# Encoder trunk: two attention branches, output projection and gated feed-forward block

A Trainium2 kernel in Tile, and a series of changes to it. Each change is traced through the code, then its result is given.

The kernel takes 1280 tokens, 256 of a prompt and 1024 of samples, through normalised projections, two attention branches, an output projection and a gated feed-forward block. Operands are split into an F32R high and low part, and `mm3` adds high by high, high by low and low by high in PSUM. In `attend` the scores go to an `S0` or `S1` tile, VectorE takes the row maximum, ScalarE the exponential with its sum, and TensorE transposes the weights and multiplies them by V. In the later part `out_proj` runs tile by tile while callbacks in `between` insert the transposes of neighbouring tiles, and the feed-forward products then accumulate in M0 and M1 banks. Pools with a fixed number of slots per tag hold the tiles, and the scheduler's tracked reads, writes and slot releases order the engines.

## The inputs

The reference program's inputs, by name, type and shape:

~~~text
x_prompt: float32 [1, 256, 1024]
x_sample: float32 [1, 1024, 1024]
attn_norm_g: float32 [1, 1024]
w_in: float32 [1, 1024, 2208]
q_norm_g: float32 [1, 384]
kv_norm_g: float32 [1, 256]
w_uq: float32 [1, 384, 768]
w_ukv: float32 [1, 256, 1024]
na_rpb: float32 [1, 8, 15, 31]
mla_out_g: float32 [1, 512]
na_out_g: float32 [1, 512]
w_o: float32 [1, 1024, 1024]
ffn_norm_g: float32 [1, 1024]
w_gate: float32 [1, 1024, 2816]
w_up: float32 [1, 1024, 2816]
w_down: float32 [1, 2816, 1024]
final_norm_g: float32 [1024]
~~~

## The kernel

This version passes the check below. Parts that the changes do not touch are left out, as marked.

~~~python
import math
from contextlib import ExitStack
from functools import partial
import numpy as np
import concourse.bass as bass
import concourse.tile as tile
from concourse import mybir
from concourse.masks import make_identity
from concourse._compat import with_exitstack
F32 = mybir.dt.float32
F32R = mybir.dt.float32r
AF = mybir.ActivationFunctionType
ALU = mybir.AluOpType
AX = mybir.AxisListType
PSUM = bass.MemoryType.PSUM
P = 128
D = 1024
NTOK_P, NTOK_S = 256, 1024
NTOK = NTOK_P + NTOK_S
NT = NTOK // P
KC = D // P
QR, KVR, RD = 384, 256, 32
CW = QR + KVR + RD
HEADS = 8
PAIRS = HEADS // 2
DH = 64
DFF = 2816
NF = DFF // P
EPS = 1e-6
NEG = -1e30
QSCALE = 96 ** -0.5
NSCALE = 0.125
CHUNKS = ((0, 256), (256, 512), (768, 512))
@with_exitstack
def encoder_trunk(ctx: ExitStack, tc: tile.TileContext, x_tm, x_T, g_attn, w_c, w_v, w_qk,
# ... lines 36 to 47 left out
    def pool(name, bufs=1, side=None, space=None):
        kw = {"reuse_waits": "tile"}
        if side:
            kw["side"] = side
        if space:
            kw["space"] = space
        return tc.alloc_tile_pool(name=name, bufs=bufs, **kw)
    def load(out, in_):
        nc.sync.dma_start(out=out, in_=in_)
    def store(out, in_):
        nc.scalar.dma_start(out=out, in_=in_)
    def store_p(out, in_):
        nc.gpsimd.dma_start(out=out, in_=in_)
    def store_r(out, in_):
        nc.scalar.dma_start(out=out.bitcast(F32), in_=in_.bitcast(F32))
    def load_r(out, in_):
        nc.sync.dma_start(out=out.bitcast(F32), in_=in_.bitcast(F32))
    const = pool("const")
    ctx.enter_context(tc.manual_schedule(engines={mybir.EngineType.SP}))
    ident = const.tile([P, P], F32, name="ident")
    make_identity(nc, ident)
    ones = const.tile([P, P], F32, name="ones")
    nc.vector.memset(ones, 1.0)
    mhalf = const.tile([P, 2], F32, name="mhalf")
    nc.vector.memset(mhalf, -0.5)
    def rstd_of(out, ss, n):
        w = out.shape[1]
        nc.gpsimd.tensor_scalar(out=out, in0=ss, scalar1=1.0 / n, scalar2=EPS,
                                op0=ALU.mult, op1=ALU.add)
        return nc.gpsimd.tensor_tensor(out=out, in0=out, in1=mhalf[:, 0:w], op=ALU.pow).ins
    def split_w(hi, lo, raw):
        nc.gpsimd.tensor_scalar(out=hi, in0=raw, scalar1=1.0, scalar2=1.0, op0=ALU.mult,
                                op1=ALU.mult)
        return nc.gpsimd.tensor_tensor(out=lo, in0=raw, in1=hi, op=ALU.subtract).ins
    def split_ps(hi, lo, ps):
        i = nc.scalar.copy(out=hi, in_=ps)
        nc.vector.tensor_sub(out=lo, in0=ps, in1=hi)
        return i.ins
    def split_ps_scaled(hi, lo, ps, s):
        nc.scalar.activation(hi, ps, AF.Copy, scale=s)
        nc.vector.scalar_tensor_tensor(out=lo, in0=ps, scalar=s, in1=hi,
                                       op0=ALU.mult, op1=ALU.subtract)
    def mm3(out, sh, sl, mh, ml, first, last, onto=False):
        kw = {"skip_group_check": True} if onto else {}
        nc.tensor.matmul(out, lhsT=sh, rhs=mh, start=first, stop=False, **kw)
        nc.tensor.matmul(out, lhsT=sh, rhs=ml, start=False, stop=False, **kw)
        return nc.tensor.matmul(out, lhsT=sl, rhs=mh, start=False, stop=last, **kw).ins
    p1 = pool("p1")
    hT_h = p1.tile([P, KC, NTOK], F32R, name="hT_h")
    hT_l = p1.tile([P, KC, NTOK], F32R, name="hT_l")
# ... lines 98 to 102 left out
    ga = p1.tile([P, KC], F32, name="ga")
    gq_b = ra.tile([P, QR + KVR], F32, name="gq_b")
    ck = ra.tile([P, NT, RD], F32, name="ck")
    sk = ra.tile([P, NT, RD], F32, name="sk")
    wr = ra.tile([P, 2, 3, 256], F32R, name="wr")
    wc, step, rrs = [], {}, {}
    HOLD = {(0, 768): (9, 1), (1, 0): (7, 3), (1, 256): (9, 3), (1, 768): (9, 2)}
    NU = 5
    def split_g(h, l, raw, kc):
        i = nc.scalar.activation(h, raw, AF.Copy, scale=ga[:, kc:kc + 1])
        nc.vector.scalar_tensor_tensor(out=l, in0=raw, scalar=ga[:, kc:kc + 1], in1=h,
                                       op0=ALU.mult, op1=ALU.subtract)
        return i.ins
    def load_wc(kc):
        nm = {0: "wqk_raw", 1: "wqk_h", 2: "wqk_l", 3: "wqk_h", 4: "wqk_l", 7: "wqk_raw"}.get(kc)
        raw = (rb.tile([P, KC, P], F32, name=nm, bufs=1 if nm == "wqk_raw" else 2)
               .rearrange("p a b -> p (a b)")[:, 0:CW] if nm else
               rx.tile([P, CW], F32, name="wc_raw", bufs=2))
        h = ra.tile([P, CW], F32R, name=f"wc_h{kc}")
        l = ra.tile([P, CW], F32R, name=f"wc_l{kc}")
# ... lines 123 to 128 left out
    def split_x(t, xT, ks=slice(0, KC)):
        sl = (slice(None), ks, slice(t * P, (t + 1) * P))
        nc.scalar.copy(out=hT_h[sl], in_=xT[:, ks])
        nc.vector.tensor_sub(out=hT_l[sl], in0=xT[:, ks], in1=hT_h[sl])
    def load_part(t, a, b):
        load(xu[t][:, a:b], x_T[t, :, a:b])
        split_x(t, xu[t], slice(a, b))
    def load_x(t):
        x = rx.tile([P, D], F32, name="x", bufs=2)
        load(x, x_tm[t * P:(t + 1) * P, :])
        return x
    def rms_x(x):
        ss = ra.tile([P, 1], F32, name="ssx", bufs=2)
        nc.scalar.activation(x, x, AF.Square, accum_out=ss)
        r = ra.tile([P, 1], F32, name="rx", bufs=4)
        rstd_of(r, ss, D)
        return r
    def scale_x(t, xT, r):
        rm = ra.tile([P, P], F32, name="r_m", bufs=2)
        nc.gpsimd.tensor_scalar(out=rm, in0=ones, scalar1=r, scalar2=1.0, op0=ALU.mult,
                                op1=ALU.mult)
        rr = px.tile([P, P], F32, name="rr")
# ... lines 151 to 153 left out
    def load_tile(t):
        xT = rx.tile([P, KC, P], F32, name="xT", bufs=3)
        load(xT, x_T[t])
        return xT, load_x(t)
    def norm_tile(t, xT, x):
        scale_x(t, xT, rms_x(x))
    def latents(t, r0=None):
        ts_ = slice(t * P, (t + 1) * P)
        pq = pa.tile([P, 512], F32, name="lat", bufs=4)[:, 0:QR]
        pk = pa.tile([P, 512], F32, name="lat", bufs=4)[:, 0:KVR + RD]
# ... lines 164 to 168 left out
        ss = ra.tile([P, 2], F32, name="ssc", bufs=2)
        r = ra.tile([P, 2], F32, name="rc", bufs=2)
        c = ra.tile([P, CW], F32, name="c", bufs=2)
        junk = ra.tile([P, QR], F32, name="junk")
        kr = c[:, QR + KVR:]
        t2 = ra.tile([P, RD], F32, name="kr_t", bufs=2)
# ... lines 175 to 197 left out
        stg = ra.tile([P, 2, 6, P], F32R, name="stg", bufs=2)
        last = t == NT - 1
        tq = pa.tile([P, 4, P], F32, name="lat" if last else "trc", bufs=4 if last else 1)
# ... lines 201 to 203 left out
        tk = (pa if t + 3 >= NT else px).tile([P, 4, P], F32, name="lat" if last else "trc",
# ... lines 205 to 213 left out
    def load_wr():
        raw = (rb.tile([P, KC, P], F32, name="wqk_raw").rearrange("p a b -> p (a b)")
               [:, 0:768].rearrange("p (c n) -> p c n", c=3))
        load(raw, w_qr)
        split_w(wr[:, 0], wr[:, 1], raw)
    def rope_q(t, stg):
        ts_ = slice(t * P, (t + 1) * P)
        last = t >= NT - 2
        bank = pa.tile([P, 512], F32, name="lat" if last else "pr", bufs=4 if last else 1)
# ... lines 223 to 227 left out
        t1 = ra.tile([P, HEADS, RD], F32, name="qr1", bufs=2)
        t2 = ra.tile([P, HEADS, RD], F32, name="qr2", bufs=2)
# ... lines 230 to 240 left out
        sr = ra.tile([P, 2, 2, P], F32R, name="sr", bufs=2)
# ... lines 242 to 244 left out
    xu = [rx.tile([P, KC, P], F32, name="xT", bufs=3) for _ in range(3)]
# ... lines 246 to 257 left out
    for t in (3, 4):
        xu.append(rb.tile([P, KC, P], F32, name="wqk_h", bufs=2))
# ... lines 260 to 288 left out
    def qk_weights(i):
        raw = rb.tile([P, KC, P], F32, name="wqk_raw")
        load(raw, w_qk[i])
        wh = rb.tile([P, KC, P], F32R, name="wqk_h", bufs=2)
        wl = rb.tile([P, KC, P], F32R, name="wqk_l", bufs=2)
# ... lines 294 to 298 left out
    def qk_ftile(i, chunks=CHUNKS):
# ... lines 300 to 302 left out
        if i not in qk:
            qk[i] = ([dst.tile([P, NTOK], F32R, name=f"{nm}{x}") for x in "ab"] +
                     [dst.tile([P, NTOK], F32R, name="kl") if nm == "k" else None])
        ab, kl = qk[i][0:2], qk[i][2]
        for c0, cn in chunks:
            o = pj.tile([P, 512], F32, name="pj", bufs=2)[:, 0:cn]
# ... lines 309 to 341 left out
    V = rV.tile([P, NT, 512], F32, name="V")
    rv = pool("rv", side="right")
    wv = []
    for kc in range(KC):
        raw = rv.tile([P, 512], F32, name="wv_raw", bufs=8)
        load(raw, w_v[kc])
        h = rv.tile([P, 512], F32R, name=f"wv_h{kc}")
        l = rv.tile([P, 512], F32R, name=f"wv_l{kc}")
        step["wv", kc] = split_g(h, l, raw, kc)
        wv.append((h, l))
    for t in range(NT):
        ts_ = slice(t * P, (t + 1) * P)
        pv = pb.tile([P, 512], F32, name="na_t", bufs=2)
# ... lines 355 to 362 left out
    mi_s = rcm.tile([P, 2, 384], F32, name="mi_s")
    mp_s = rcm.tile([P, 2, 256], F32, name="mp_s")
    load(mi_s[:, 0], m_int)
    load(mi_s[:, 1], m_edge)
    qz = [[rcm.tile([P, P], F32R, name=f"qz{hh}{n}") for n in range(2)] for hh in range(2)]
# ... lines 368 to 371 left out
    def na_bias(p):
        g = rcm.tile([P, 16, 2, 24], F32, name="g_s")
# ... lines 374 to 378 left out
        if p < PAIRS - 1:
            bs = rc.tile([P, 2, 2, 384], F32, name="b_s")
            bs = [bs[:, hh] for hh in range(2)]
            bp = rc.tile([P, 2, 2, 256], F32, name="b_p")
        else:
            bs = [rb.tile([P, KC, P], F32, name="wqk_h", bufs=2).rearrange("p a b -> p (a b)")
                  [:, 0:768].rearrange("p (e n) -> p e n", e=2) for _ in range(2)]
            bp = rb.tile([P, 2, 2, 256], F32, name="wqk_raw")
# ... lines 387 to 395 left out
        gp = rcm.tile([P, 2, 4, 2, 64], F32, name="g_p")
# ... lines 397 to 410 left out
    def na_pair(p, bs, bp):
# ... lines 412 to 414 left out
        if last:
            out = rc.tile([P, 2, 2, 384], F32, name="b_s").rearrange("p a b c -> p (a b c)")
            out = out[:, 0:10 * P].rearrange("p (u a b) -> p u a b", u=10, a=2)
        for n_unit, (kind, j) in enumerate(units):
# ... lines 419 to 427 left out
            l = rc.tile([P, 2], F32, name="na_l", bufs=3)
            nm = rc.tile([P, 2], F32, name="na_m", bufs=3)
            o = pb.tile([P, 2, DH], F32, name="na_o", bufs=2)
            for hh in range(2):
                hs = slice(64 * hh, 64 * hh + 64)
                s = pb.tile([P, 384], F32, name="na_s", bufs=2)[:, 0:n]
# ... lines 434 to 451 left out
                sb = rc.tile([P, 384], F32, name="na_sb", bufs=4)[:, 0:n]
# ... lines 453 to 457 left out
                tp = pb.tile([P, 384], F32, name="na_t", bufs=2)[:, 0:n]
                for i in range(len(kts)):
                    nc.tensor.transpose(tp[:, i * P:(i + 1) * P], sb[:, i * P:(i + 1) * P], ident)
                pt = rc.tile([P, 384], F32, name="na_pt", bufs=3)[:, 0:n]
# ... lines 462 to 471 left out
            r = rc.tile([P, 2], F32, name="na_r", bufs=3)
            nc.vector.reciprocal(r, l)
            bt = out[:, n_unit] if last else rc.tile([P, 2, DH], F32, name="na_b", bufs=4)
# ... lines 475 to 510 left out
    k_slot = [[rslot["k" + x].tile([P, 2, 1024], F32R, name=f"mk{i}{x}") for i in range(2)]
              for x in "eo"]
    q_slot = [[rslot["q" + x].tile([P, 2, 512], F32R, name=f"mq{i}{x}") for i in range(2)]
              for x in "ABC"]
    qp_slot = [rslot["qp"].tile([P, 2, 256], F32R, name=f"mqp{i}") for i in range(2)]
    kp_slot = [rslot["kp"].tile([P, 2, 256], F32R, name=f"mkp{i}") for i in range(2)]
# ... lines 517 to 521 left out
    def s_tile():
        i = forced.pop(0) if forced else 1 - s_count[0]
        s_count[0] = i
        return (pp2[0], ppb)[i].tile([P, 1024], F32, name=f"S{i}")
    def as_banks(fn, after=()):
        pp2[0].release()
        h = pool("pph", space=PSUM, side="right")
        r = fn(lambda: h.tile([P, 512], F32, name="SH", bufs=2))
        h.release()
        pp2[0] = pool("ppa", space=PSUM, side="right")
        forced[:] = after
        return r
    def small_w(src, n):
        raw = lw.tile([P, 512], F32, name="w2_raw", bufs=2)
        rv_ = raw[:, 0:n * P].rearrange("p (a b) -> p a b", b=P)
        load(rv_, src)
        w = lw.tile([P, 2, 3, P], F32R, name="w2", bufs=3)
        split_w(w[:, 0, 0:n], w[:, 1, 0:n], rv_)
        return w
    cT = [[None] * 5 for _ in range(2)]
    def load_cT(a, b, s):
        x = lc.tile([P, b - a, NTOK], F32R, name=f"cT{s}{a}")
        load_r(x, cT_d[s, a:b].rearrange("c p t -> p c t"))
        for c in range(a, b):
            cT[s][c] = x[:, c - a]
    vt, wv2 = {}, []
    def make_V():
        for t in list(range(2, NT)) + [0, 1]:
            ts_ = slice(t * P, (t + 1) * P)
            pv = pp.tile([P, 512], F32, name="o", bufs=2)
            for c in range(2):
                mm3(pv, cT[0][3 + c][:, ts_], cT[1][3 + c][:, ts_], wv2[c][:, 0], wv2[c][:, 1],
                    c == 0, c == 1)
            v = rslot[f"lv{t % 2}"].tile([P, HEADS, 2, DH], F32R, name=f"v{t}")
            split_ps(v[:, :, 0], v[:, :, 1], pv.rearrange("p (h d) -> p h d", d=DH))
            vt[t] = v
        for i in range(2):
            for x in (q_slot[1][i], q_slot[2][i]):
                zero_spare(x, i)
    def zero_spare(x, i):
        rows = x[96:128] if i == 0 else x[0:32]
        for s in range(2):
            for a in range(0, x.shape[-1], min(512, x.shape[-1])):
                nc.gpsimd.memset(rows[:, s, a:a + min(512, x.shape[-1])].bitcast(F32), 0.0)
    def q_tile(p, i, ch):
        x = qp_slot[i] if ch == 0 else q_slot[(2 * p + ch - 1) % 3][i]
        r0, hrow = 64 - 32 * i, 32 * ((2 * p + i) % 4)
        a, n = CHUNKS[ch]
        load_r(x[r0:r0 + 32],
               rope_d[p // 2, :, hrow:hrow + 32, a:a + n].rearrange("s p t -> p s t"))
        return x
    def k_tile(p, i, ch):
        x = kp_slot[i] if ch == 0 else k_slot[p % 2][i]
        r0 = 64 - 32 * i
        a, n = ((0, 256), (256, 1024))[ch]
        if p < 2 and (ch == 1 or p == 0):
            load_r(x[r0:r0 + 32], kr_d[:, :, a:a + n].rearrange("s p t -> p s t"))
            zero_spare(x, i)
        return x
    def put_q(x, i, ps):
        rs = slice(64 * i, 64 * i + 64)
        split_ps_scaled(x[rs, 0], x[rs, 1], ps[rs], QSCALE)
    def passes(outs, w, c0, nk):
        for k in range(nk):
            for n, (i, m) in enumerate(((0, 0), (0, 1), (1, 0))):
                for o, a, w_ in outs:
                    nc.tensor.matmul(o, lhsT=w[:, i, k], rhs=cT[m][c0 + k][:, a:a + w_],
                                     start=k == 0 and n == 0, stop=k == nk - 1 and n == 2)
    def project(w, c0, nk, bank, a, n):
        ps = bank()[:, 0:n]
        passes([(ps, a, n)], w, c0, nk)
        return ps
    def split_k(K, ch, o, n, ps):
        for i in range(2):
            rs = slice(64 * i, 64 * i + 64)
            nc.scalar.copy(out=K[i][ch][rs, 0, o:o + n], in_=ps[rs])
        for i in range(2):
            rs = slice(64 * i, 64 * i + 64)
            nc.vector.tensor_sub(out=K[i][ch][rs, 1, o:o + n], in0=ps[rs],
                                 in1=K[i][ch][rs, 0, o:o + n])
    def project_first():
        wk = small_w(w_k[0], 2)
        for s in range(2):
            load_cT(3, 5, s)
        wq = small_w(w_qn[0], 3)
        K = [[k_tile(0, i, ch) for ch in range(2)] for i in range(2)]
        for s in range(2):
            load_cT(0, 3, s)
        for c in range(2):
            raw = lw.tile([P, 512], F32, name="w2_raw", bufs=2)
            load(raw, w_uv[c])
            wt = q_slot[2][c]
            split_w(wt[:, 0], wt[:, 1], raw)
            wv2.append(wt)
        Q = [[q_tile(0, i, ch) for ch in range(2)] for i in range(2)]
        for i in range(2):
            for x in (q_slot[0][i], qp_slot[i]):
                zero_spare(x, i)
        def held(n):
            return tc.issue_after(step["na", PAIRS - 1, (0, 2, 5, 7)[n]])
        def body(bank):
            for o in (0, 512):
                with held(o // 512):
                    ps = project(wk, 3, 2, bank, 256 + o, 512)
                split_k(K, 1, o, 512, ps)
            with held(2):
                ps = project(wq, 0, 3, bank, 256, 512)
            for i in range(2):
                put_q(Q[i][1], i, ps)
            ps = bank()
            with held(3):
                passes([(ps[:, 0:256], 0, 256)], wk, 3, 2)
                passes([(ps[:, 256:512], 0, 256)], wq, 0, 3)
            split_k(K, 0, 0, 256, ps[:, 0:256])
            for i in range(2):
                put_q(Q[i][0], i, ps[:, 256:512])
        as_banks(body)
        forced[:] = (0,)
        return Q, K, wq
    cur = project_first()
    def small_bank():
        return pp.tile([P, 512], F32, name="o", bufs=2)
    def project_pair(p):
        wq = small_w(w_qn[p], 3)
        wk = small_w(w_k[p], 2)
        K = [[k_tile(p, i, ch) for ch in range(2)] for i in range(2)]
        Q = [[q_tile(p, i, ch) for ch in range(2)] for i in range(2)]
        def body(bank):
            for ch, o, a, n, place in ((1, 0, 256, 512, bank), (1, 512, 768, 512, bank),
                                       (0, 0, 0, 256, small_bank)):
                split_k(K, ch, o, n, project(wk, 3, 2, place, a, n))
            ps = project(wq, 0, 3, bank, 256, 512)
            for i in range(2):
                put_q(Q[i][1], i, ps)
            ps = project(wq, 0, 3, small_bank, 0, 256)
            for i in range(2):
                put_q(Q[i][0], i, ps)
        as_banks(body, (1, 1))
        return Q, K, wq
    def project_rest(p, Q, wq):
        for i in range(2):
            Q[i].append(q_tile(p, i, 2))
        def body(bank):
            ps = project(wq, 0, 3, bank, 768, 512)
            for i in range(2):
                put_q(Q[i][2], i, ps)
        as_banks(body, (0,))
    def attend(p, Q, K, c_lo, c_hi, sample, between=None):
        ntok = NTOK_S if sample else NTOK_P
        base = NTOK_P if sample else 0
        nkt = ntok // P
        step = min(512, ntok)
        ngrp = max(1, nkt // 4)
        gk = nkt // ngrp
        for c in range(c_lo, c_hi):
            for i in range(2):
                q = Q[i][1 + c // 2] if sample else Q[i][0]
                k = K[i][1] if sample else K[i][0]
                q0 = (c % 2) * 256
                l = p2.tile([P, 2], F32, name="ml", bufs=3)
                nm = p2.tile([P, 2], F32, name="mm", bufs=3)
                if sample:
                    pt = [[rp.tile([P, 4, 256], F32R, name="PT", bufs=6) for _ in range(ngrp)]
                          for _ in range(2)]
                else:
                    both = rp.tile([P, 2, 2, 256], F32R, name="PT", bufs=6)
                    pt = [[both[:, 0]], [both[:, 1]]]
                for u in range(2):
                    us = slice(u * P, (u + 1) * P)
                    qs = slice(q0 + u * P, q0 + (u + 1) * P)
                    S = s_tile()[:, 0:ntok]
                    for a in range(0, ntok, step):
                        mm3(S[:, a:a + step], q[:, 0, qs], q[:, 1, qs],
                            k[:, 0, a:a + step], k[:, 1, a:a + step], True, True)
                    nc.vector.reduce_max(out=nm[:, u:u + 1], in_=S, axis=AX.X, negate=True)
                    ex = p2.tile([P, 1024], F32, name="ex", bufs=2)[:, 0:ntok]
                    nc.scalar.activation(ex, S, AF.Exp, bias=nm[:, u:u + 1], scale=1.0,
                                         accum_out=l[:, u:u + 1])
                    for g in range(ngrp):
                        tp = pp.tile([P, 4, P], F32, name="tp", bufs=2)[:, 0:gk]
                        for j in range(gk):
                            kt = g * gk + j
                            nc.tensor.transpose(tp[:, j], ex[:, kt * P:(kt + 1) * P], ident)
                        split_ps(pt[0][g][:, :, us], pt[1][g][:, :, us], tp)
                if between is not None:
                    between()
                    between = None
                oT = pp.tile([P, 512], F32, name="o", bufs=2)[:, 0:256]
                for s in range(2):
                    for kt in range(nkt):
                        vv = vt[base // P + kt][:, 2 * p + i].rearrange("p s d -> p (s d)")
                        g, j = kt // gk, kt % gk
                        nc.tensor.matmul(oT, lhsT=vv, rhs=pt[s][g][:, j],
                                         start=kt == 0 and s == 0,
                                         stop=kt == nkt - 1 and s == 1)
                os_ = p2.tile([P, 256], F32, name="os", bufs=2)
                nc.scalar.copy(out=os_, in_=oT)
                op = pp.tile([P, 512], F32, name="o", bufs=2)[:, 0:256]
                for u in range(2):
                    us = slice(u * P, (u + 1) * P)
                    last_os[0] = nc.tensor.transpose(op[:, us], os_[:, us], ident).ins
                ob = p2.tile([P, 2, 2, DH], F32, name="ob", bufs=2)
                nc.scalar.copy(out=ob.rearrange("p u s d -> p (u s d)"), in_=op)
                r = p2.tile([P, 2], F32, name="mr", bufs=3)
                nc.vector.reciprocal(r, l)
                nc.gpsimd.tensor_tensor(out=ob[:, :, 0], in0=ob[:, :, 0], in1=ob[:, :, 1],
                                        op=ALU.add)
                if i == 0:
                    at = p2.tile([P, 2, P], F32, name="at", bufs=2)
                nc.gpsimd.tensor_tensor(out=at[:, :, i * DH:(i + 1) * DH], in0=ob[:, :, 0],
                                        in1=r.unsqueeze(2).to_broadcast([P, 2, DH]),
                                        op=ALU.mult)
            row = base + c * 256
            store(a_d[row:row + 256, p * P:(p + 1) * P].rearrange("(u t) f -> t u f", u=2), at)
    for p in range(PAIRS):
        attend(p, cur[0], cur[1], 0, 1, True, make_V if p == 0 else None)
        if p == 0:
            project_rest(0, cur[0], cur[2])
        attend(p, cur[0], cur[1], 0, 1, False)
        nxt = project_pair(p + 1) if p + 1 < PAIRS else None
        attend(p, cur[0], cur[1], 1, 2, True)
        if nxt:
            project_rest(p + 1, nxt[0], nxt[2])
        attend(p, cur[0], cur[1], 2, 4, True)
        cur = nxt
    for x in reversed(lstack):
# ... lines 748 to 751 left out
    NQ = NTOK // 2
    XC = 428
    XN = (XC, XC, NTOK - 2 * XC)
# ... lines 755 to 757 left out
    SE_t = rS.tile([P, 10 * 2 * XC], F32R, name="SE")
    SE = SE_t.rearrange("p (n s c t) -> p n s c t", n=5,
                                                               s=2, c=2)
    st = rS.tile([P, 2, 2, XC], F32, name="st")
    S = {n: (SE[:, i, 0], SE[:, i, 1]) for i, n in enumerate((9, 13, 17, 3, 2))}
    X = {(k, j): rX.tile([P, 2, XC], F32, name=f"x{k}{j}") for k in range(4) for j in range(3)}
    X["14"], X["16"] = st[:, 0], st[:, 1]
    raw = rY.tile([P, 2, 8, 256], F32, name="wraw")
    ring = [rY.tile([P, 2, 2, 256], F32R, name=f"wr{n}") for n in range(2)]
    tmp = [rY.tile([P, 2, 256], F32, name="wt0")]
# ... lines 768 to 772 left out
    gm = rw.tile([P, KC], F32, name="gm")
    gf = rm.tile([P, KC], F32, name="gf")
    load(gm, g_mix)
    wo = []
    def load_wo(n, pl, nm):
        raws = pl.tile([P, 2, D], F32, name=nm)
        for j in range(2):
            kc, raw = 2 * n + j, raws[:, j]
            load(raw, w_o[kc])
            nc.gpsimd.tensor_scalar(out=raw, in0=raw, scalar1=gm[:, kc:kc + 1], scalar2=1.0,
                                    op0=ALU.mult, op1=ALU.mult)
            wt = rw.tile([P, 2, D], F32R, name=f"wo{kc}")
            split_w(wt[:, 0], wt[:, 1], raw)
            wo.append(wt)
    mixed = [None]
    def mix_in(t):
        ts_ = slice(t * P, (t + 1) * P)
        mx = rm.tile([P, D], F32, name="m", bufs=3)
        load(mx[:, 0:512], a_d[ts_, :])
        load(mx[:, 512:], b_d[ts_, :])
        if t == 0:
            junk[0] = rm.tile([P, D], F32, name="m", bufs=3)[:, 0:512]
        ss = rm.tile([P, 2], F32, name="ssm", bufs=2)
        r = rm.tile([P, 2], F32, name="rm", bufs=2)
        for i in range(2):
            nc.scalar.activation(junk[t > 1], mx[:, i * 512:(i + 1) * 512], AF.Square,
                                 accum_out=ss[:, i:i + 1])
        rstd_of(r, ss, 512)
        for i in range(2):
            hs = slice(i * 512, (i + 1) * 512)
            mixed[0] = nc.gpsimd.tensor_scalar(out=mx[:, hs], in0=mx[:, hs],
                                               scalar1=r[:, i:i + 1], scalar2=1.0,
                                               op0=ALU.mult, op1=ALU.mult).ins
        return mx
    def mix_T(t, mn):
        mT = (rt1 if t % 2 else rt0).tile([P, 2, KC, P], F32R, name=f"mT{t % 2}")
        def half(q):
            tr = po.tile([P, 4, P], F32, name="trm", bufs=1)
            for i in range(4):
                kc = 4 * q + i
                nc.tensor.transpose(tr[:, i], mn[:, kc * P:(kc + 1) * P], ident)
            hi, lo = mT[:, 0, 4 * q:4 * q + 4], mT[:, 1, 4 * q:4 * q + 4]
            last_split[0] = nc.scalar.copy(out=hi, in_=tr).ins
            last_low[0] = nc.vector.tensor_sub(out=lo, in0=tr, in1=hi).ins
        return mT, half
    last_low = [None]
    def load_x(t):
        x = rxm.tile([P, D], F32, name="x", bufs=2)
        load(x, x_tm[t * P:(t + 1) * P, :])
        return x
    def out_proj(t, mT, x, between):
        ps = {}
        order = [(hf, kc) for hf in range(2) for kc in range(KC)]
        if t == NT - 1:
            order = [(hf, kc) for kc in (4, 0, 1, 5, 2, 3, 6, 7) for hf in range(2)]
        count_ = [0, 0]
        for at, (hf, kc) in enumerate(order):
            hs = slice(hf * 512, (hf + 1) * 512)
            if hf not in ps:
                ps[hf] = po.tile([P, 512], F32, name="po", bufs=2)
            with ExitStack() as es:
                if t == 0 and hf:
                    es.enter_context(tc.issue_after(last_os[0]))
                last = mm3(ps[hf], mT[:, 0, kc], mT[:, 1, kc], wo[kc][:, 0, hs],
                           wo[kc][:, 1, hs], count_[hf] == 0, count_[hf] == KC - 1)
            count_[hf] += 1
            if count_[hf] == KC:
                added[0] = nc.vector.tensor_add(out=x[:, hs], in0=ps[hf], in1=x[:, hs]).ins
            if at in between:
                between[at]()
        return last
    normed, added = [None], [None]
    def ffn_in(t, x):
        h2 = rm.tile([P, D], F32, name="m", bufs=3)
        ss = rm.tile([P, 1], F32, name="ssh", bufs=2)
        r = rm.tile([P, 1], F32, name="rh", bufs=2)
        nc.scalar.activation(h2, x, AF.Square, accum_out=ss)
        store(xm_d[t], x)
        normed[0] = rstd_of(r, ss, D)
        scaled[0] = nc.vector.tensor_scalar(out=h2, in0=x, scalar1=r, scalar2=1.0, op0=ALU.mult,
                                            op1=ALU.mult).ins
        cuts, a = [], t * P
        while a < (t + 1) * P:
# ... lines 856 to 859 left out
        def half(q):
            tr = po.tile([P, 4, P], F32, name="trm" if t >= NT - 2 and q else "trh", bufs=1)
            for i in range(4):
                kc = 4 * q + i
                tp = nc.tensor.transpose(tr[:, i], h2[:, kc * P:(kc + 1) * P], ident)
            for j, to, of in cuts:
                if q == 0:
                    for k in range(2):
                        ev[0] = nc.vector.tensor_mul(
                            out=X[k, j][:, :, to], in0=tr[:, 2 * k:2 * k + 2, of],
                            in1=gf[:, 2 * k:2 * k + 2].unsqueeze(2).to_broadcast(
                                [P, 2, of.stop - of.start])).ins
                else:
                    for i in range(4):
                        nc.scalar.activation(X[2 + i // 2, j][:, i % 2, to], tr[:, i, of],
                                             AF.Copy, scale=gf[:, 4 + i:5 + i])
            return tp.ins
        return half
    ev, scaled = [None], [None]
    def put_S(n, raw_, negate=False):
        h, l = S[n]
        if negate:
# ... lines 882 to 889 left out
    ADD, SUB = ALU.add, ALU.subtract
    def sums(eng, cs, *steps):
        for o, a, op, b in steps:
            for c in (0, 1) if halves_[0] else (slice(0, 2),):
                eng.tensor_tensor(out=X[o][:, c, cs], in0=X[a][:, c, cs], in1=X[b][:, c, cs], op=op)
    FULL = slice(0, XC)
    dve, gps = nc.vector, nc.gpsimd
    def add_(o, a, op, b):
        return lambda: sums(dve, FULL, (o, a, op, b))
    def put_(n, at):
        return lambda: put_S(n, X[at])
    FIRST = (add_((1, 0), (1, 0), SUB, (0, 0)), put_(3, (1, 0)), add_((2, 0), (3, 0), SUB, (2, 0)),
             add_((2, 0), (2, 0), ADD, (1, 0)), put_(9, (2, 0)), add_((3, 0), (3, 0), SUB, (0, 0)),
             put_(2, (3, 0)))
    SECOND = (put_(13, (0, 1)), add_((2, 1), (3, 1), SUB, (2, 1)), add_((2, 1), (2, 1), SUB, (2, 0)),
              add_((3, 0), (3, 1), SUB, (3, 0)), put_(17, (2, 1)), add_("14", (2, 1), ADD, (1, 1)),
              add_((0, 1), (0, 1), SUB, (3, 0)), add_((1, 1), (1, 1), SUB, (3, 0)))
    def third_2(eng, cs):
        sums(eng, cs, ((1, 0), (1, 2), SUB, (1, 0)), ("16", (2, 1), ADD, (1, 2)),
             ((2, 0), (1, 2), SUB, (2, 0)), ((2, 0), (2, 0), SUB, (2, 2)),
             ((2, 2), (2, 2), SUB, "16"), ((1, 2), (3, 2), SUB, (1, 0)),
             ((3, 1), (2, 0), ADD, (3, 1)),
             ((3, 2), (2, 0), ADD, (3, 2)))
    def cast_w(hi, lo, raw_, eng=None):
        i0 = nc.scalar.copy(out=hi, in_=raw_)
        cast[0] = i0.ins
        i1 = (eng or nc.gpsimd).tensor_tensor(out=lo, in0=raw_, in1=hi, op=SUB)
        return i0.ins, i1.ins
    cast = [None]
    def sum_w(o, a, op, b, eng=None):
        (eng or nc.gpsimd).tensor_tensor(out=o, in0=a, in1=b, op=op)
    src = (w_gate, w_up)
    def load_raw(fp, i):
        load(raw[:, i], src[i][fp])
    pm = [pool("pm0", space=PSUM)]
    for n, (pl, nm) in enumerate(((rw, "wo4"), (rw, "wo5"), (rw, "wo6"), (rt0, "mT0"))):
        load_wo(n, pl, nm)
    junk = [None, pm[0].tile([P, 512], F32, name="M0", bufs=4)]
    cur, half = mix_T(0, mix_in(0))
    half(0)
    half(1)
    load(gf, g_ffn)
    ahead = mix_in(1)
    def B(k, i=slice(0, 2)):
        return raw[:, i, k]
# ... lines 935 to 962 left out
    JOBS = {4: (None, None, FIRST[0]), 5: FIRST[1:4], 6: FIRST[4:7], 7: (None, None, SECOND[0]),
            8: SECOND[1:4] + SECOND[5:6]}
    def behind_now(ins, job):
        if job:
            with tc.issue_after(ins):
                job()
    pe_order = ExitStack()
    last_half = None
    for t in range(NT):
# ... lines 972 to 991 left out
        if t == NT - 1:
            with tc.issue_after(scaled[0]):
                for job in SECOND[4:5] + SECOND[6:]:
                    job()
        between = {}
        if t + 1 < NT:
            nxt, half_m = mix_T(t + 1, ahead)
            def second_m(half_m=half_m, jobs=jobs):
                half_m(1)
                behind_now(last_low[0], jobs[0])
            between[1] = lambda: half_m(0)
            between[5] = second_m
        if t:
            def first_h(half=last_half, jobs=jobs):
                half(0)
                behind_now(ev[0], jobs[2])
                if t == 8:
                    behind_now(ev[0], jobs[3])
            between[9 if t < 9 else 8] = first_h
            between[12 if t < 9 else 11] = lambda half=last_half: half(1)
        if t < NT - 1:
            between[7] = lambda jobs=jobs: behind_now(added[0], jobs[1])
        out_proj(t, cur, x, between)
        if t == NT - 1:
            break
        last_half = ffn_in(t, x)
        with tc.issue_after(normed[0]):
            next(early, None)
# ... lines 1020 to 1023 left out
    l4 = [pool("l4s"), pool("l4w"), pool("l4c")]
    ls, lw, lC = l4
    ring += [lw.tile([P, 2, 2, 256], F32R, name=f"wr{n}") for n in (2, 3)]
    tmp += [lw.tile([P, 2, 256], F32, name=f"wt{n}") for n in (1, 2)]
    for n in range(4):
        load_r(ring[n], wop_d[(9, 17, 13, 14)[n]])
    for n in (14, 5, 6):
        S[n] = ls.tile([P, 2, 2, XC], F32R, name=f"s{n}")
        S[n] = S[n][:, 0], S[n][:, 1]
        put_S(n, X[{14: "14", 5: (1, 1), 6: (0, 1)}[n]])
    G, U = [lC.tile([P, 2, NTOK], F32, name="C", bufs=3) for _ in range(2)]
    last_half = ffn_in(9, x)
    def xm_in(q):
        last_half(q)
        if q == 0:
            return
        for p_ in reversed(r3):
            p_.release()
        po.release()
        pm.append(pool("pm1", space=PSUM, side="right"))
        l4.append(pool("l4t"))
    def xslot(k, j):
        return rX.tile([P, 2, XC], F32R, name=f"x{k}{j}")
    PLACE = {12: ((1, 1), (0, 1)), 7: ((2, 1), (2, 2)), 8: ((3, 2), (0, 2)),
             20: ((1, 2), (3, 0)), 19: ((1, 0), (2, 0))}
    RAW = {10: (0, 0), 18: (3, 0), 5: (1, 1), 6: (0, 1), 14: "14", 16: "16", 1: (2, 2),
           15: (1, 0), 20: (2, 0), 11: (0, 2), 12: (3, 2), 7: (0, 2), 19: (3, 1), 8: (1, 2),
           4: (0, 0)}
    def build_S(n):
        if n in PLACE:
            S[n] = tuple(xslot(*x) for x in PLACE[n])
        elif n == 4:
            S[n] = xslot(3, 1), l4[3].tile([P, 2, XC], F32R, name="sx")
        elif n == 15:
            S[n] = rS.tile([P, 2, 2, XC], F32R, name="st")
            S[n] = S[n][:, 0], S[n][:, 1]
        else:
            S[n] = l4[3].tile([P, 2, 2, XC], F32R, name=f"s{n}")
# ... lines 1062 to 1069 left out
    SEQ = ((1, "A", ((0, 2),)), (9, "C", ((1, 0), (1, 2))), (17, "B", ((1, 1),)),
# ... lines 1071 to 1081 left out
    SEQL = ((9, "C", ((1, 0), (1, 2))), (17, "B", ((1, 1), (1, 2), (1, 0))), (13, "C", ()),
# ... lines 1083 to 1089 left out
    def new_bank(at=None):
        if at is None:
            at = banks[0] % 2
            banks[0] += 1
        return pm[at].tile([P, 512], F32, name=f"M{at}", bufs=4)[:, 0:XC]
    def product(C, chains, written, seq, at, w, bank=None):
        n, ch, out = seq[at]
        onto = ch in chains
        if not onto:
            chains[ch] = new_bank(bank)
        ps = chains[ch]
        h, l = S[n]
        for kc in range(2):
            ks = slice(kc * P, (kc + 1) * P)
            last = mm3(ps, w[0][:, ks], w[1][:, ks], h[:, kc], l[:, kc], kc == 0 and not onto,
                       kc == 1, onto)
        for f, j in out:
            o = C[:, f, j * XC:j * XC + XN[j]]
            if (f, j) not in written and bank == 0 and seq is SEQ0 and not at:
                evicted[0] = nc.vector.tensor_copy(out=o, in_=ps[:, 0:XN[j]]).ins
                written.add((f, j))
            elif (f, j) in written:
                evicted[1] = evicted[0]
                evicted[0] = nc.vector.tensor_add(out=o, in0=ps[:, 0:XN[j]], in1=o).ins
            else:
                nc.scalar.copy(out=o, in_=ps[:, 0:XN[j]])
                written.add((f, j))
        return last
    ACT_OP = {3: ("11",), 4: ("22",), 2: ("21", ALU.add, "22"), 7: ("12", ALU.subtract, "22"),
              1: ("11", ALU.add, "22"), 6: ("21", ALU.subtract, "11"),
              5: ("12", ALU.add, "11")}
    INTO = {7: "12", 1: "11", 2: "22"}
    def block(Y, b):
        T, fi = int(b[0]) - 1, int(b[1]) - 1
        return Y[:, fi, T * NQ:(T + 1) * NQ]
    def gate(G, f):
        nc.scalar.activation(G[:, f], G[:, f], AF.Silu)
# ... lines 1127 to 1140 left out
    ALL = ("22", 4, "12", 7, "11", 3, 5, 1, "21", 2, 6)
    def new_C():
        return lC.tile([P, 2, NTOK], F32, name="C", bufs=3)
    def split_f(o, raw_, eng=None):
        nc.scalar.copy(out=o[:, 0], in_=raw_)
        last_low[0] = (eng or nc.vector).tensor_tensor(out=o[:, 1], in0=raw_, in1=o[:, 0],
                                                       op=SUB).ins
    def operands_of(i, t, slots, on_dve):
        def b(k):
            return raw[:, i, k]
# ... lines 1151 to 1175 left out
        def make(at):
            v = value(SEQL[at][0])
            s = slots[at % len(slots)]
            cast_w(s[:, 0], s[:, 1], v, nc.vector if SEQL[at][0] in on_dve else None)
            return s
        return make
    BANK = {0: 0, 1: 0, 4: 1, 7: 1, 9: 0, 10: 0, 12: 1, 14: 1}
    BUILD = {4: 18, 6: 1, 7: 11, 8: 12, 9: 7, 10: 8, 11: 10, 12: 16, 13: 20, 14: 15, 15: 19,
             16: 4}
    chains, written = ({}, {}), (set(), set())
    for at in range(20):
        if at and at + 3 < 20:
            load_r(ring[(at + 3) % 4], wop_d[SEQ0[at + 3][0]])
        if at in (5, 7):
            load_raw(1, at == 7)
# ... lines 1191 to 1194 left out
        for i, C in enumerate((G, U)):
            product(C, chains[i], written[i], SEQ0, at, (w[:, 0, i], w[:, 1, i]), BANK.get(at))
            if (at, i) in ((2, 1), (3, 0)):
                xm_in(at - 2)
# ... lines 1199 to 1202 left out
    def pairs(i):
        def pair(a, b=None):
            return raw[:, i, a:b] if b else raw[:, i, a]
        def two(a):
            return raw[:, i].rearrange("p (r k) n -> p r k n", r=2)[:, :, a]
        T0, T1, T2_ = tmp
        def split(v, names, eng=None):
            s = ring[count[0] % len(ring)]
            count[0] += 1
            cast_w(s[:, 0], s[:, 1], v, eng)
            for x, n in enumerate(names):
                for m in (n if isinstance(n, tuple) else (n,)):
                    ops_[m] = s[:, 0, x], s[:, 1, x]
        ops_ = {}
        def step(k):
            if k == 0:
                sum_w(T0, pair(5, 7), ADD, pair(6, 8))
# ... lines 1220 to 1246 left out
    LAST = (1, 3, 8, 7, 11, 16, 15, 14, 19)
    NH = NF // 2
    EARLY = 4
    ops, w_ring, a_ring = {}, [], []
    def down_first():
# ... lines 1252 to 1262 left out
        for what, f in ((w_ring, 0), (a_ring, 0), (w_ring, 1), (w_ring, 2), (a_ring, 1),
                        (a_ring, 2), (a_ring, 3), (w_ring, 3)):
            if what is w_ring and f == 3:
                w_ring.append(rS.tile([P, 4 * XC], F32R, name="st")[:, 0:1024]
# ... lines 1267 to 1277 left out
    def advance(now):
        while done[0] < len(jobs):
# ... lines 1280 to 1286 left out
            state[m][0](k)
            if k == 8 and m + 2 < len(plan):
                load_raw(*plan[m + 2])
            done[0] += 1
    STEPS = {(0, 0): ((0, 1), 3), (0, 1): (1,), (0, 2): (7,), (0, 4): (2,), (0, 8): (5,),
             (0, 12): (6,), (1, 12): ("22", 4), (1, 16): ("12",), (1, 18): ((0, 0),),
             (1, 19): ((0, 2),)}
    STEPS_1 = {1: ("22", 4), 2: ("12",), 4: (7,), 8: ("11", 3), 10: (1,), 12: ("21",), 16: (2,)}
    STEPS_2 = {1: (5,), 4: (6,)}
    for n, (fp, i) in enumerate(plan):
        C = new_C()
        if i == 0:
            old, G = (G, U), C
        else:
            U = C
# ... lines 1302 to 1344 left out
    NLAST = 5
# ... lines 1346 to 1349 left out
    gl_b = r5a.tile([P, D], F32, name="gl_b")
    halves = r5a.tile([P, 5], F32, name="halves")
    a_ring.append(r5b.tile([P, 2, NQ], F32R, name="ah"))
    w_ring.append(r5b.tile([P, 2, 512], F32R, name="wh"))
    B_OP = {1: ("11", ALU.add, "22"), 3: ("12", ALU.subtract, "22"), 6: ("11", ALU.add, "12"),
            5: ("22",), 2: ("11",), 4: ("21", ALU.subtract, "11"), 7: ("21", ALU.add, "22")}
    def load_w(m, f):
# ... lines 1357 to 1360 left out
        if ("t", dh, f) not in wraw:
            pl = l5r if dh == 1 and f < NH - 1 else r5a
            wraw["t", dh, f] = pl.tile([P, 2, 512], F32, name=f"w{dh}_{f}")
# ... lines 1364 to 1372 left out
    def load_a(m, f):
        araw[m, f] = r5b.tile([P, NQ], F32, name="as", bufs=4)
        load(araw[m, f], act_d[m][f])
    def act_operand(m, f):
        h = a_ring[steps.index((m, f)) % 5]
        split_f(h, araw.pop((m, f)))
        return h
    def w_operand(m, f):
        src = [wraw[b, f] for b in B_OP[m] if isinstance(b, str)]
        raw = src[0]
        if len(src) == 2:
            raw = r5b.tile([P, 512], F32, name="ws", bufs=2)
# ... lines 1385 to 1396 left out
    def final(n):
        x = xs[n]
        yo = r5a.tile([P, D], F32, name="yo", bufs=2)
        ss = r5a.tile([P, 1], F32, name="ssy", bufs=3)
        r = r5a.tile([P, 1], F32, name="ry", bufs=3)
# ... lines 1402 to 1405 left out
        store(y[n * P:(n + 1) * P, :], yo)
    def prepare(n, junk):
        x, half = xs[n], halves[:, n:n + 1]
        nc.scalar.activation(junk, x[:, 512:], AF.Square, accum_out=half)
        nc.vector.tensor_scalar(out=half, in0=half, scalar1=1.0 / D, scalar2=EPS,
                                op0=ALU.mult, op1=ALU.add)
        nc.gpsimd.tensor_tensor(out=x[:, 512:], in0=x[:, 512:], in1=gl_b[:, 512:], op=ALU.mult)
    def final_half(n, ps, cuts):
        x, half = xs[n], halves[:, n:n + 1]
        yo = l5r.tile([P, 2, 512], F32, name=f"w1_{n}").rearrange("p a b -> p (a b)")
        ss = r5a.tile([P, 2], F32, name="ssz", bufs=3)
        r = r5a.tile([P, 1], F32, name="ry", bufs=3)
# ... lines 1418 to 1427 left out
    def right_half(n, yo, x, r):
        nc.scalar.activation(yo[:, 512:], x[:, 512:], AF.Copy, scale=r)
        load(y[n * P:(n + 1) * P, 0:512], yo[:, 0:512])
        store(y[n * P:(n + 1) * P, 512:], yo[:, 512:])
    D_OUT = {1: (("11", 1), ("22", 1)), 2: (("21", 1), ("22", -1)), 3: (("12", 1), ("22", 1)),
# ... lines 1433 to 1435 left out
    AHEAD, LOADED = 2, 6
    steps = [(m, f) for m in SEQ2 for f in range(NH)]
    def fetch(m, f):
        if (m, f) not in ops:
            ops[m, f] = act_operand(m, f), w_operand(m, f)
    def bring(m, f):
# ... lines 1442 to 1448 left out
        if at <= f < at + 5 and m in (5, 3, 1):
            n = f - at + (0 if m == 5 else 5)
            if m != 1:
                xs[n] = l5x.tile([P, D], F32, name="x5", bufs=10)
# ... lines 1453 to 1460 left out
    for i, (m, f) in enumerate(steps):
# ... lines 1462 to 1465 left out
        if f == 0:
            ps = [pd.tile([P, 512], F32, name="d", bufs=8) for _ in range(5)]
# ... lines 1468 to 1500 left out
def _order():
    p = np.arange(NTOK_P).reshape(4, 2, 32).transpose(1, 0, 2).reshape(-1)
    s = np.arange(NTOK_S).reshape(16, 8, 8).transpose(1, 0, 2).reshape(-1)
    return p, s
# ... lines 1505 to 1566 left out
_ORDER = ["x_tm", "x_T", "g_attn", "w_c", "w_v", "w_qk", "g_q", "g_kv", "w_qn", "w_qr", "w_k", "w_uv",
          "rpb_s", "rpb_p", "g_mix", "w_o", "g_ffn", "w_gate", "w_up", "w_down", "g_fin",
          "cos_k", "sin_k", "m_int", "m_edge", "m_prompt"]
def kernel(**inputs):
# ... lines 1571 to 1575 left out
    for name in _ORDER:
        arrays[f"in_{name}_dram"] = f[name]
        args.append(nc.dram_tensor(f"in_{name}_dram", f[name].shape,
                                   mybir.dt.from_np(f[name].dtype), kind="ExternalInput").ap())
    args.append(nc.dram_tensor("out_0_dram", (NTOK, D), F32, kind="ExternalOutput").ap())
# ... lines 1581 to 1591 left out
~~~

## The check

Each version is built for the chip and then run in the instruction-level simulator with its race detector on. The run must end, and the outputs must be finite and agree with the reference within bounds. A version can fail by a data race (a PSUM bank conflict among them), a semaphore race, a deadlock, NaN or inf, wrong values, a read of memory that it has not written, or a refusal by the build. The simulator fills memory that was never written with NaN and refuses most reads of bytes that still belong to an earlier tile. Tile gives a tile its slot at its first write; tiles of one tag take their slots in the order in which the code first writes them, while other ready work may be reordered; a deadlock over slots is found when the kernel is built.

## Change 1, to the kernel above

~~~diff
--- before.py
+++ after.py
@@ -858,7 +858,10 @@
             cuts.append((j, slice(a - j * XC, e - j * XC), slice(a - t * P, e - t * P)))
             a = e
         def half(q):
-            tr = po.tile([P, 4, P], F32, name="trm" if t >= NT - 2 and q else "trh", bufs=1)
+            if q and t < NT - 2:
+                tr = junk[2].rearrange("p (a b) -> p a b", a=4)
+            else:
+                tr = po.tile([P, 4, P], F32, name="trm" if q else "trh", bufs=1)
             for i in range(4):
                 kc = 4 * q + i
                 tp = nc.tensor.transpose(tr[:, i], h2[:, kc * P:(kc + 1) * P], ident)
@@ -924,7 +927,7 @@
     pm = [pool("pm0", space=PSUM)]
     for n, (pl, nm) in enumerate(((rw, "wo4"), (rw, "wo5"), (rw, "wo6"), (rt0, "mT0"))):
         load_wo(n, pl, nm)
-    junk = [None, pm[0].tile([P, 512], F32, name="M0", bufs=4)]
+    junk = [None] + [pm[0].tile([P, 512], F32, name="M0", bufs=4) for _ in range(2)]
     cur, half = mix_T(0, mix_in(0))
     half(0)
     half(1)
@@ -1007,8 +1010,8 @@
                 behind_now(ev[0], jobs[2])
                 if t == 8:
                     behind_now(ev[0], jobs[3])
-            between[9 if t < 9 else 8] = first_h
-            between[12 if t < 9 else 11] = lambda half=last_half: half(1)
+            between[10 if t < 9 else 8] = first_h
+            between[13 if t < 9 else 11] = lambda half=last_half: half(1)
         if t < NT - 1:
             between[7] = lambda jobs=jobs: behind_now(added[0], jobs[1])
         out_proj(t, cur, x, between)
@@ -1194,8 +1197,8 @@
         w = ring[at % 4]
         for i, C in enumerate((G, U)):
             product(C, chains[i], written[i], SEQ0, at, (w[:, 0, i], w[:, 1, i]), BANK.get(at))
-            if (at, i) in ((2, 1), (3, 0)):
-                xm_in(at - 2)
+            if at == 3:
+                xm_in(i)
     pe_order.close()
     gate(G, 1)
     gate(G, 0)
@@ -1291,7 +1294,7 @@
     STEPS = {(0, 0): ((0, 1), 3), (0, 1): (1,), (0, 2): (7,), (0, 4): (2,), (0, 8): (5,),
              (0, 12): (6,), (1, 12): ("22", 4), (1, 16): ("12",), (1, 18): ((0, 0),),
              (1, 19): ((0, 2),)}
-    STEPS_1 = {1: ("22", 4), 2: ("12",), 4: (7,), 8: ("11", 3), 10: (1,), 12: ("21",), 16: (2,)}
+    STEPS_1 = {1: ("22", 4), 2: ("12",), 4: (7,), 8: ("11", 3), 11: (1,), 14: ("21",), 17: (2,)}
     STEPS_2 = {1: (5,), 4: (6,)}
     for n, (fp, i) in enumerate(plan):
         C = new_C()
~~~

The change puts the second-half FFN transposes of tiles before NT-2 in a new M0 bank, junk[2], shifts two between positions, runs both xm_in calls at step 3, and delays three STEPS_1 entries. Two things are to be checked: whether junk[2] gives back its M0 slot before the four chains of steps 0 and 1 need it, and whether xm_in(1) releases po and opens pm1 before any M1 bank is requested.

`pm0` has four M0 slots. `junk[1]` takes one from `mix_in(2)` on, and `junk[2]` takes another at tile 0's `half(1)`. `BANK` sends steps 0 and 1 to M0, for G and for U, so two of those four chains need the junk slots. `junk[1]` is last written by `mix_in(9)`, whose tile iteration 8 hands to `mix_T`. `junk[2]` is last used by tile 7, whose `half(1)` stands at `between[13]` of iteration 8; tiles 8 and 9 use trm. All these accesses precede step 0 and none needs its products, so both slots come back.

`xm_in(i)` follows each product of step 3. In `xm_in(1)`, `last_half(1)` puts in the last po work, then `po.release()` and `pm.append(...)` run. The first 1 in `BANK` belongs to step 4, so `pm[1]` exists by then. po gives up 2 + 1 + 1 banks, exactly M1's four.

Positions 10 and 13 collide with none of 1, 5 and 7. The delayed `STEPS_1` entries keep their order.

Verdict: it passes the check.

Result: the version passed the check.

## Change 2, on top of change 1

~~~diff
--- before.py
+++ after.py
@@ -858,10 +858,7 @@
             cuts.append((j, slice(a - j * XC, e - j * XC), slice(a - t * P, e - t * P)))
             a = e
         def half(q):
-            if q and t < NT - 2:
-                tr = junk[2].rearrange("p (a b) -> p a b", a=4)
-            else:
-                tr = po.tile([P, 4, P], F32, name="trm" if q else "trh", bufs=1)
+            tr = po.tile([P, 4, P], F32, name="trm" if t >= NT - 2 and q else "trh", bufs=1)
             for i in range(4):
                 kc = 4 * q + i
                 tp = nc.tensor.transpose(tr[:, i], h2[:, kc * P:(kc + 1) * P], ident)
@@ -927,7 +924,7 @@
     pm = [pool("pm0", space=PSUM)]
     for n, (pl, nm) in enumerate(((rw, "wo4"), (rw, "wo5"), (rw, "wo6"), (rt0, "mT0"))):
         load_wo(n, pl, nm)
-    junk = [None] + [pm[0].tile([P, 512], F32, name="M0", bufs=4) for _ in range(2)]
+    junk = [None, pm[0].tile([P, 512], F32, name="M0", bufs=4)]
     cur, half = mix_T(0, mix_in(0))
     half(0)
     half(1)
~~~

The change drops junk[2] and returns the second-half FFN transposes of tiles before NT-2 to the single trh buffer of po, keeping the later between positions and both xm_in calls at step 3. Two things are to be checked: whether the second half's transposes overwrite trh only after the tensor_mul reads of the first half, and whether every po tile is finished when xm_in(1) releases the pool.

Iteration t, for t from 1 to 8, calls tile t-1's `half(0)` at position 10 and its `half(1)` at 13, and for these tiles, 0 to 7, both request `trh` with `bufs=1`. The second request is a new tile, which takes the slot at its first transpose, after the first tile's last reader. Those readers are the `nc.vector.tensor_mul` calls over `cuts`; of TensorE's work they need only transposes issued at position 10. TensorE therefore waits for VectorE and VectorE for nothing behind it. The next tile's `half(0)` waits likewise for the `nc.scalar.activation` reads.

The tags of po are `po`, `trm` and `trh`. Every `po` tile ends with the `tensor_add` in `out_proj`, and the loop over t is over before step 0. What remains is tile 9: `xm_in(0)` uses `trh`, `xm_in(1)` uses `trm`, and both trace their transposes and reads ahead of `po.release()`. The first M1 bank is asked for at step 4. The matmul that opens an M1 bank waits for those of these reads that were made in its own bank; of TensorE's work, these reads wait only for transposes issued at step 3, so no circle forms and no live bank is overwritten.

Verdict: it passes the check.

Result: the version passed the check.

## Change 3, to the kernel above

~~~diff
--- before.py
+++ after.py
@@ -555,14 +555,13 @@
             v = rslot[f"lv{t % 2}"].tile([P, HEADS, 2, DH], F32R, name=f"v{t}")
             split_ps(v[:, :, 0], v[:, :, 1], pv.rearrange("p (h d) -> p h d", d=DH))
             vt[t] = v
-        for i in range(2):
-            for x in (q_slot[1][i], q_slot[2][i]):
-                zero_spare(x, i)
     def zero_spare(x, i):
         rows = x[96:128] if i == 0 else x[0:32]
         for s in range(2):
             for a in range(0, x.shape[-1], min(512, x.shape[-1])):
                 nc.gpsimd.memset(rows[:, s, a:a + min(512, x.shape[-1])].bitcast(F32), 0.0)
+    def halves_of(i):
+        return slice(64 * i, 64 * i + 64), slice(64 - 64 * i, 128 - 64 * i)
     def q_tile(p, i, ch):
         x = qp_slot[i] if ch == 0 else q_slot[(2 * p + ch - 1) % 3][i]
         r0, hrow = 64 - 32 * i, 32 * ((2 * p + i) % 4)
~~~

The change removes the zero_spare calls on q_slot[1] and q_slot[2] from make_V and adds an uncalled helper, halves_of. Two things are to be checked: whether the spare 32 rows of q_slot[1] are written by something else before mm3 in attend reads all 128 partitions, and whether what split_w leaves in the spare rows of q_slot[2] meets only zero rows of k_slot.

`put_q` fills rows 0–63 for i = 0 and 64–127 for i = 1; `q_tile` loads 32 rotary rows from `64 - 32 * i`, so 64–95 and 32–63. Rows 96–127 and 0–31 are left to `zero_spare`, which, of the query slots, `project_first` still calls for `q_slot[0]` and `qp_slot` only. `project_rest(0, ...)` takes index (0 + 2 - 1) % 3 = 1, so `Q[0][2]` is `q_slot[1][0]`, named mq0B. At c = 2, `attend(p, cur[0], cur[1], 2, 4, True)` gives `q[:, 0, qs]` to `mm3` as `lhsT` over all 128 partitions. Nothing writes rows 96–127 of mq0B: they are untouched memory or still belong to an earlier tile, and the simulator passes neither, so this read fails.

`q_slot[2]` is covered whole by `split_w(wt[:, 0], wt[:, 1], raw)`, so its spare rows keep finite parts of `w_uv`. `k_tile` zeroes the matching rows of both `k_slot` generations while p < 2, and the product adds zero there.

On a chip the same zero rows would cancel any finite leftover in mq0B, though a NaN or an infinity there would still spoil the score.

Verdict: it reads memory that it has not written, or goes out of bounds.

Result: the version read memory that it had not written, or went out of bounds.

~~~text
RuntimeError: Attempt to read data for sbuf tensor mq0B_4463 (id: 590) accessed memory that's potentially conflicting with
  - na_sb_4237 (line 452, id: 551)
  - na_sb_4382 (line 452, id: 579)
~~~

## Change 4, on top of change 1

~~~diff
--- before.py
+++ after.py
@@ -532,12 +532,13 @@
         forced[:] = after
         return r
     def small_w(src, n):
-        raw = lw.tile([P, 512], F32, name="w2_raw", bufs=2)
+        raw = lw.tile([P, 512], F32, name="w2_raw")
         rv_ = raw[:, 0:n * P].rearrange("p (a b) -> p a b", b=P)
         load(rv_, src)
         w = lw.tile([P, 2, 3, P], F32R, name="w2", bufs=3)
         split_w(w[:, 0, 0:n], w[:, 1, 0:n], rv_)
         return w
+    k_rot = rslot["p2"].tile([P, 512], F32R, name="k_rot")
     cT = [[None] * 5 for _ in range(2)]
     def load_cT(a, b, s):
         x = lc.tile([P, b - a, NTOK], F32R, name=f"cT{s}{a}")
@@ -555,32 +556,50 @@
             v = rslot[f"lv{t % 2}"].tile([P, HEADS, 2, DH], F32R, name=f"v{t}")
             split_ps(v[:, :, 0], v[:, :, 1], pv.rearrange("p (h d) -> p h d", d=DH))
             vt[t] = v
-        for i in range(2):
-            for x in (q_slot[1][i], q_slot[2][i]):
-                zero_spare(x, i)
     def zero_spare(x, i):
         rows = x[96:128] if i == 0 else x[0:32]
         for s in range(2):
             for a in range(0, x.shape[-1], min(512, x.shape[-1])):
                 nc.gpsimd.memset(rows[:, s, a:a + min(512, x.shape[-1])].bitcast(F32), 0.0)
+    def halves_of(i):
+        return slice(64 * i, 64 * i + 64), slice(64 - 64 * i, 128 - 64 * i)
     def q_tile(p, i, ch):
         x = qp_slot[i] if ch == 0 else q_slot[(2 * p + ch - 1) % 3][i]
         r0, hrow = 64 - 32 * i, 32 * ((2 * p + i) % 4)
         a, n = CHUNKS[ch]
-        load_r(x[r0:r0 + 32],
-               rope_d[p // 2, :, hrow:hrow + 32, a:a + n].rearrange("s p t -> p s t"))
+        rot = rope_d[p // 2, :, hrow:hrow + 32, a:a + n]
+        if ch:
+            for s in range(2):
+                o = halves_of(i)[1].start + 32 * s
+                load_r(x[o:o + 32, 0], rot[s])
+        else:
+            load_r(x[r0:r0 + 32], rot.rearrange("s p t -> p s t"))
+        return x
+    def rot_tile(p, i, c):
+        x = p2.tile([P, P], F32R, name="rot", bufs=3)
+        hrow, a = 32 * ((2 * p + i) % 4), NTOK_P + 256 * c
+        for u in range(2):
+            for g in range(2):
+                o = 64 * u + 32 * g
+                load_r(x[o:o + 32], rope_d[p // 2, 0, hrow:hrow + 32, a + P * u:a + P * (u + 1)])
         return x
     def k_tile(p, i, ch):
         x = kp_slot[i] if ch == 0 else k_slot[p % 2][i]
         r0 = 64 - 32 * i
         a, n = ((0, 256), (256, 1024))[ch]
-        if p < 2 and (ch == 1 or p == 0):
+        if ch == 1 and p < 2:
+            for s in range(2):
+                o = halves_of(i)[1].start + 32 - 32 * s
+                load_r(x[o:o + 32, 0], kr_d[s, :, a:a + n])
+        elif p == 0:
             load_r(x[r0:r0 + 32], kr_d[:, :, a:a + n].rearrange("s p t -> p s t"))
             zero_spare(x, i)
         return x
-    def put_q(x, i, ps):
-        rs = slice(64 * i, 64 * i + 64)
-        split_ps_scaled(x[rs, 0], x[rs, 1], ps[rs], QSCALE)
+    def put_q(x, i, ps, sample=True):
+        own, oth = halves_of(i)
+        split_ps_scaled(x[own, 0], x[own, 1], ps[own], QSCALE)
+        if sample:
+            nc.scalar.activation(x[oth, 1], ps[own], AF.Copy, scale=QSCALE)
     def passes(outs, w, c0, nk):
         for k in range(nk):
             for n, (i, m) in enumerate(((0, 0), (0, 1), (1, 0))):
@@ -596,27 +615,31 @@
             rs = slice(64 * i, 64 * i + 64)
             nc.scalar.copy(out=K[i][ch][rs, 0, o:o + n], in_=ps[rs])
         for i in range(2):
-            rs = slice(64 * i, 64 * i + 64)
-            nc.vector.tensor_sub(out=K[i][ch][rs, 1, o:o + n], in0=ps[rs],
-                                 in1=K[i][ch][rs, 0, o:o + n])
+            own, oth = halves_of(i)
+            nc.vector.tensor_sub(out=K[i][ch][oth if ch else own, 1, o:o + n], in0=ps[own],
+                                 in1=K[i][ch][own, 0, o:o + n])
+            if ch:
+                nc.gpsimd.tensor_copy(out=K[i][ch][own, 1, o:o + n], in_=K[i][ch][own, 0, o:o + n])
     def project_first():
         wk = small_w(w_k[0], 2)
         for s in range(2):
             load_cT(3, 5, s)
         wq = small_w(w_qn[0], 3)
+        for g in range(4):
+            a = NTOK_P + 512 * (g % 2)
+            load_r(k_rot[32 * g:32 * g + 32], kr_d[0, :, a:a + 512])
         K = [[k_tile(0, i, ch) for ch in range(2)] for i in range(2)]
         for s in range(2):
             load_cT(0, 3, s)
         for c in range(2):
-            raw = lw.tile([P, 512], F32, name="w2_raw", bufs=2)
+            raw = lw.tile([P, 512], F32, name="w2_raw")
             load(raw, w_uv[c])
             wt = q_slot[2][c]
             split_w(wt[:, 0], wt[:, 1], raw)
             wv2.append(wt)
         Q = [[q_tile(0, i, ch) for ch in range(2)] for i in range(2)]
         for i in range(2):
-            for x in (q_slot[0][i], qp_slot[i]):
-                zero_spare(x, i)
+            zero_spare(qp_slot[i], i)
         def held(n):
             return tc.issue_after(step["na", PAIRS - 1, (0, 2, 5, 7)[n]])
         def body(bank):
~~~

The change rearranges the rows of the sample q_slot and k_slot tiles, loads k_rot, defines rot_tile, drops several zero_spare calls and gives w2_raw the pool's default buffer count. Two things are to be checked: whether the three products of mm3 in attend form the full score from the new row layout, and whether put_q, called with its default sample=True, leaves the rotary and spare rows of qp_slot intact.

In a sample q tile, half 0 now holds q high in its own 64 rows and rotary high, rotary low in the others; half 1 holds q low and, in the others, q high. Half 0 of k holds k high, then rotary low, rotary high; half 1 holds k high again and, in the other rows, k low. `attend` still calls `mm3`. Its `q[:, 0, qs]` by `k[:, 1, a:a + step]` counts q high by k high a second time and multiplies rotary q by k low. Its `q[:, 1, qs]` by `k[:, 0, a:a + step]` multiplies q high by rotary k. Rotary high by rotary high is formed nowhere. Every sample score is wrong.

Both `put_q(Q[i][0], ...)` calls take `sample=True`. For i = 0, `nc.scalar.activation(x[oth, 1], ps[own], ...)` overwrites rows 64–127 of half 1, where rotary low and the zeros lay. The key's rows 96–127 are zero, but 64–95 hold rotary k, so q high by rotary k enters the prompt scores at full size.

The sample `attend` comes first in the loop; the second fault spoils the prompt output independently.

Verdict: it gives wrong values.

Result: the version gave wrong values.

~~~text
output 0 (1, 256, 1024): relative error 2.668e-01 (under 2e-2 is asked for); farthest at (0, 80, 252): -2.4001944065093994 for -1.0038623809814453
output 1 (1, 1024, 1024): relative error 3.581e-01 (under 2e-2 is asked for); farthest at (0, 727, 957): -0.5370001196861267 for 1.5376005172729492
~~~

## Change 5, to the kernel above

~~~diff
--- before.py
+++ after.py
@@ -858,7 +858,10 @@
             cuts.append((j, slice(a - j * XC, e - j * XC), slice(a - t * P, e - t * P)))
             a = e
         def half(q):
-            tr = po.tile([P, 4, P], F32, name="trm" if t >= NT - 2 and q else "trh", bufs=1)
+            if q and t < NT - 2:
+                tr = junk[2].rearrange("p (a b) -> p a b", a=4)
+            else:
+                tr = po.tile([P, 4, P], F32, name="trm" if q else "trh", bufs=1)
             for i in range(4):
                 kc = 4 * q + i
                 tp = nc.tensor.transpose(tr[:, i], h2[:, kc * P:(kc + 1) * P], ident)
@@ -924,7 +927,7 @@
     pm = [pool("pm0", space=PSUM)]
     for n, (pl, nm) in enumerate(((rw, "wo4"), (rw, "wo5"), (rw, "wo6"), (rt0, "mT0"))):
         load_wo(n, pl, nm)
-    junk = [None, pm[0].tile([P, 512], F32, name="M0", bufs=4)]
+    junk = [None] + [pm[0].tile([P, 512], F32, name="M0", bufs=4) for _ in range(2)]
     cur, half = mix_T(0, mix_in(0))
     half(0)
     half(1)
~~~

The change allocates a second M0 bank, junk[2], and sends the second-half FFN transposes of tiles before NT-2 there instead of to trh. Two things are to be checked: whether junk[2] gives back its M0 slot before the four chains of steps 0 and 1 need it, and whether each tile's transposes into junk[2] wait for the preceding tile's scalar.activation reads of it.

`junk[1]` and `junk[2]` are two tiles of tag M0, which has `bufs=4`. `BANK` maps steps 0 and 1 to M0, and each step opens a chain for G and one for U, so two chains wait for the junk slots. `junk[1]` is written last by `mix_in(9)`, whose tile goes into `mix_T` in iteration 8. `junk[2]` serves `q and t < NT - 2`, that is tiles 0 to 7; tile 7's `half(1)` is called at `between[12]` of iteration 8. Both uses end before step 0 and depend on no product of it, so the slots return and the chains proceed.

`half(1)` writes four blocks `tr[:, i]` of 128 columns, which fill the 512 of the bank, and `nc.scalar.activation` reads each block once per cut. The next tile writes the same tile object one iteration later, so its transposes carry a write-after-read dependency on those activations. TensorE waits for ScalarE; of TensorE's work the activations need only their own transposes. Reads and writes of that bank never overlap.

`half(0)` keeps `trh`, and tiles 8 and 9 keep `trm` for their second half.

Verdict: it passes the check.

Result: the version passed the check.
